# A change to a kernel

A Trainium2 kernel in raw Bass. Each change is traced through the code before it is run; then its result is given, and at the end why.

## The inputs

From the reference program:

~~~python
D_MODEL = 1024
BATCH = 1
SEQ = 512
DEPTH = 1
DEC_BATCH = 8
DEC_SEQ = 8
PAST_LEN = 1024
PAGE_SIZE = 128
C_CONV = 512
CONV_K = 31
N_HEADS = 8
N_KV = 2
HEAD_DIM = 64
HPG = N_HEADS // N_KV
CMP_BLOCK = 32
CMP_STRIDE = 16
CMP_RATIO = CMP_BLOCK // CMP_STRIDE
SEL_BLOCK = 64
N_SEL = 16
WINDOW = 512
Q_BLOCK = 128
ROPE_THETA = 10000.0
FORCE_BONUS = 1000.0
NEG_INF = -1e30
N_GROUPS = 4
EXP_PER_GROUP = 8
N_EXPERTS = N_GROUPS * EXP_PER_GROUP
TOP_K_IN_GROUP = 2
D_EXPERT = 128
EPS = 1e-6
KV_W = N_KV * HEAD_DIM
IN_SPLITS = (2 * C_CONV, N_HEADS * HEAD_DIM, KV_W, KV_W, KV_W, KV_W, KV_W, KV_W, 3 * N_HEADS, 2 * D_MODEL)
IN_COLS = sum(IN_SPLITS)
kernel_name = 'hybrid_conformer_nsa_hmoe_step'
~~~

The reference program's inputs, by name, type and shape:

~~~text
x_prompt: float32 [1, 512, 1024]
x_sample: float32 [8, 8, 1024]
cache_k_cmp: float32 [1, 80, 128, 2, 64]
cache_v_cmp: float32 [1, 80, 128, 2, 64]
cache_k_sel: float32 [1, 80, 128, 2, 64]
cache_v_sel: float32 [1, 80, 128, 2, 64]
state_k_win: float32 [1, 8, 512, 2, 64]
state_v_win: float32 [1, 8, 512, 2, 64]
state_conv: float32 [1, 8, 30, 512]
page_table: int32 [8, 8]
g_mix: float32 [1, 1024]
w_in: float32 [1, 1024, 4376]
w_dw: float32 [1, 31, 512]
b_dw: float32 [1, 512]
conv_norm_g: float32 [1, 512]
conv_norm_b: float32 [1, 512]
w_conv_out: float32 [1, 512, 1024]
w_ck1: float32 [1, 32, 64, 64]
b_ck1: float32 [1, 64]
w_ck2: float32 [1, 64, 64]
w_cv1: float32 [1, 32, 64, 64]
b_cv1: float32 [1, 64]
w_cv2: float32 [1, 64, 64]
w_nsa_out: float32 [1, 512, 1024]
w_o: float32 [1, 1024, 1024]
g_ffn: float32 [1, 1024]
w_rg: float32 [1, 1024, 4]
b_rg: float32 [1, 4]
w_re: float32 [1, 1024, 32]
b_re: float32 [1, 32]
w_gate: float32 [1, 32, 1024, 128]
w_up: float32 [1, 32, 1024, 128]
w_down: float32 [1, 32, 128, 1024]
g_final: float32 [1024]
~~~

## The kernel

This version passes the check below. Parts that the changes do not touch are left out, as marked.

~~~python
from contextlib import ExitStack
import numpy as np
import concourse.bass as bass
from concourse import mybir
F32 = mybir.dt.float32
BF16 = mybir.dt.bfloat16
I32 = mybir.dt.int32
U16 = mybir.dt.uint16
U32 = mybir.dt.uint32
ALU = mybir.AluOpType
ACT = mybir.ActivationFunctionType
AX = mybir.AxisListType
P = 128
D = 1024
KD = D // P
SEQ, DB, DS = 512, 8, 8
NS_TOK = DB * DS
T = SEQ + NS_TOK
# ... lines 19 to 21 left out
C = 512
CC = C // P
TAPS = 31
PAD = TAPS - 1
HD = 64
NKV = 2
HPG = 4
NH = NKV * HPG
PAST = 1024
PAGE = 128
NPG = PAST // PAGE
NPHYS = DB * NPG * 5 // 4
WIN = 512
WB = WIN // P
SELB = 64
NSELB = PAST // SELB + 1
NCP = (SEQ - 32) // 16 + 1
NCS = (PAST + DS - 32) // 16 + 1
STR_S = DB * PAST // 16
STR_P = SEQ // 16
STR = STR_S + STR_P
NE = 32
NG = 4
EPG = 8
NR = NG + NE
F = 128
EPS = 1e-6
NEG = -1e30
U0, Q0, KV0, NG0, MG0, NCOL = 0, 1024, 1536, 2304, 2328, 4376
KVN = MG0 - KV0
SLOTS = 4
def mg_jobs(n0, n1):
    return [("mg", n) for n in range(n0, n1)]
ORDER = ["vecs", ("norm", 0), ("norm", 1), ("kv", 0), ("norm", 2), ("norm", 3), ("kv", 1), ("norm", 4), ("kv", 2), ("kv", 3), ("kv", 4), "cst", "wdw"]
ORDER += [("gs", 0), ("ga", 0), ("raw", 0, 0), ("kt", 0), ("gs", 1), ("raw", 0, 1), ("ga", 1), ("raw", 0, 2), ("kt", 1),
          ("gs", 2), ("raw", 0, 3), ("ga", 2), ("raw", 0, 4), ("gs", 3), ("raw", 0, 5), ("ga", 3), ("raw", 0, 6), ("raw", 0, 7), "cso"]
ORDER += [("own", 0), ("q", 0), ("w1", 0), ("w1own", 0), ("raw", 1, 0), ("raw", 1, 1), ("q", 1), ("w2", 0), ("rope", 0),
# ... lines 59 to 65 stand in the diff
for p in range(DB // 2):
    more = p + 1 < DB // 2
    ORDER += [("sel", p)] + [("turn", p - 1)] * (p > 0) + [("keys", p + 1, n) for n in (2, 0, 1)] * more + [("small", p + 1)] * more + [("mg", n) for n in pair_gates(p)]
    ORDER += [("pt", p), ("pt2", p)] + [("pcn", p + 1)] * more + [("out", p)] + [("imp", p + 1), ("head", p + 1)] * more
ORDER += [("turn", DB // 2 - 1)]
assert len(set(ORDER)) == len(ORDER)
JOB = {name: n for n, name in enumerate(ORDER)}
HOMES = {"sel": 0, "pt": 0, "small": 1, "pt2": 1, "imp": 1, "pcn": 2, "head": 2, "out": 3, "turn": 3}
PLACE, USED = [], [0] * SLOTS
for n, name in enumerate(ORDER):
    home = n % SLOTS
    if n >= JOB["small", 0]:
        home = (3 if name[1] in (23, 25, 31) else 2) if name[0] == "mg" else (2, 3, 1)[name[2]] if name[0] == "keys" else HOMES[name[0]]
    PLACE.append((home, USED[home]))
    USED[home] += 1
LATER = [USED[s] - len(range(s, len(ORDER), SLOTS)) for s in range(SLOTS)]
def home_of(j):
    return PLACE[j] if j < len(ORDER) else (j % SLOTS, j // SLOTS + LATER[j % SLOTS])
J_OUT = len(ORDER)
def conv_job(m):
    return J_OUT + 2 * m + (m < 2)
def heads_job(m):
    return J_OUT + 2 * m + (m >= 2)
LATE = [("wo", 0), ("wo", 1), ("n2", 0), ("wo", 2), ("lg", 0), ("n2", 1), ("wo", 3), ("lg", 1), ("n2", 2), ("wo", 4), ("lg", 2), ("n2", 3),
        ("lg", 3), ("n2", 4), ("lg", 4)]
JOB.update({name: J_OUT + 2 * KD + n for n, name in enumerate(LATE)})
J_POS = J_OUT + 2 * KD + len(LATE)
J_INV = J_POS + 1
# ... lines 94 to 103 left out
def build(nc, a):
    o = a["outs"]
    with ExitStack() as ctx:
# ... lines 107 to 132 left out
        def result_of(eng, *jobs, it=None, per=0):
            highest(eng, emptied, [want(j, it, per, 1) for j in jobs])
# ... lines 135 to 138 left out
        PAIRS = DB // 2
# ... lines 140 to 163 left out
        keep2 = sb("keep2", [P, CC * (PAD + SEQ) + CC * DB * (PAD + DS) + 2 * T])
        cv = sb("cv", [P, CC, T])
        oT = sb("oT", [P, HPG, T])
        keep3 = sb("keep3", [P, 4124])
        gates = sb("gates", [P, NT, 3 * NH])
        gS = sb("gS", [P, DB // 2, 3])
# ... lines 170 to 179 left out
        N_VEC = 2 * KD + 3 * CC
        vecs = sb("vecs", [P, N_VEC])
        gmix, gffn = vecs[:, 0:KD], vecs[:, KD:2 * KD]
        bdw, cng, cnb = (vecs[:, 2 * KD + n * CC:2 * KD + (n + 1) * CC] for n in range(3))
# ... lines 184 to 186 left out
        pidx = sb("pidx", [P, DB // 2 + 2 * DB], I32)
        gidx = sb("gidx", [P, DB // 2 + 2 * DB], I32)
# ... lines 189 to 197 left out
        arena = sb("arena", [P, ARENA])
        def cut(at, *shape, parts=P, base=None):
            base = arena[:, :] if base is None else base
            n = 1
            for x in shape:
                n *= x
            v = base[0:parts, at:at + n]
            if len(shape) == 2:
                v = v.rearrange("p (a b) -> p a b", b=shape[1])
            if len(shape) == 3:
                v = v.rearrange("p (a b c) -> p a b c", b=shape[1], c=shape[2])
            if len(shape) == 4:
                v = v.rearrange("p (a b c d) -> p a b c d", b=shape[1], c=shape[2], d=shape[3])
            return v
        k1, k2, k3 = keep1[:, :], keep2[:, :], keep3[:, :]
        vcS = cut(0, DB, P, parts=HD, base=k3)
        kcT = cut(1024, STR, base=k3)
        qs = cut(1568, 2, HPG, NS_TOK, base=k3)
        cosT, sinT = cut(2080, T, base=k3), cut(2656, T, base=k3)
        cosR, sinR = cut(3232, NT, 32, base=k3), cut(3392, NT, 32, base=k3)
        perm, hsum = cut(3552, P, base=k3), cut(3680, P, base=k3)
        kcB = cut(3808, 2 * STR_P, base=k3)
        vcB = cut(3872, P, parts=2 * STR_P, base=k3)
        wdw = cut(4000, CC, TAPS, base=k3)
        mg_flat = mgT[:, :, :].rearrange("p a b -> p (a b)")
        oT_flat = oT[:, :, :].rearrange("p a b -> p (a b)")
        h_flat = h[:, :, :].rearrange("p a b -> p (a b)")
        kv = cut(0, NT, KVN, base=k1)
        rot = cut(NT * KVN, NT, 2, P, base=k1)
        aP = cut(0, CC, PAD + SEQ, base=k2)
        aS = cut(CC * (PAD + SEQ), CC, DB, PAD + DS, base=k2)
        kT = cut(CC * (PAD + SEQ) + CC * DB * (PAD + DS), 2, T, base=k2)
        xs = cut(0, NT, D)
        vec_rows = cut(13600, P, parts=N_VEC)
        wkv = cut(0, KD, KVN, base=mg_flat)
        wring = [cut(5120 + 1024 * s, KD, P) for s in range(4)]
        sg = [cut(9216 + T * s, T) for s in range(2)]
        rtmp = cut(9216 + 2 * T, 2, 2, NKV, 32)
        cso = cut(9216 + 2 * T + 256, 2, C)
# ... lines 237 to 243 stand in the diff
        upper = cut(0, NKV, STR, parts=HD, base=oT_flat)
        pre = cut(2 * STR, NKV, STR, parts=HD, base=oT_flat)
        wq = wring
# ... lines 247 to 253 stand in the diff
        Pc = [cut(3584 + 256 * s, QT * NKV, STR_P) for s in range(2)]
        stats = cut(4096, 512)
        kraw = [cut(9440 + 1024 * s, NPG, P) for s in range(2)]
        ksT = [cut(1024 * s, NPG * P) for s in range(2)]
        vsel = [cut(2048 + 1024 * s, NPG, P) for s in range(2)]
        kwraw = cut(4096, 2, WB, P)
        kwT = cut(5120, 2, WIN)
        vwin = cut(6144, 2, WB, P)
        PTs = cut(7168, 12, P)
        PTn = cut(8704, 3, P, parts=HD)
        qbd = [cut(4096 + 256 * s, 2, 2, NKV * HPG * DS, base=k1) for s in range(2)]
        kdyn = [cut(4608 + 160 * s, 2, 80, base=k1) for s in range(2)]
        raw_own = cut(5120, 16, P)
        vst = cut(11760, 2, 3, P, parts=HD)
        PW = PAST + WIN + 2 * DS + NCS
        CMP0 = PW - NCS
        Ps = [cut(PW * s, PW, base=h_flat) for s in range(2)]
        snew = [cut(3230 + 16 * s, 2 * DS, base=h_flat) for s in range(2)]
        sv = [cut(3262 + 64 * s, 64, base=h_flat) for s in range(2)]
        imp = [cut(3390 + 102 * s, 6, NSELB, base=h_flat) for s in range(2)]
        pcn = cut(3594, P, base=h_flat)
        pcT = cut(3722, P, parts=HD, base=h_flat)
        osb = cut(3850, P, base=h_flat)
        rstd = cut(3978, T, base=h_flat)
        sq = cut(0, CC, T, base=h_flat)
        wco = cut(0, CC, D, base=k1)
        wno = [cut(1024 * c, D, base=k2) for c in range(3)] + [cut(12700, D)]
        gfin = cut(3072, D, base=k2)
# ... lines 282 to 297 left out
        xe = [cut(1024 * s, D, base=k2) for s in range(3)] + [cut(0, D, base=oT_flat)]
# ... lines 299 to 302 left out
        which_g, which = cut(8330, NT, 8, base=mg_flat).bitcast(U32), cut(8370, NT, 8, base=mg_flat).bitcast(U32)
# ... lines 304 to 322 left out
        diag = [[cut(2048 + P * x, P, base=oT_flat) for x in range(2)], [cut(4096 + P * x, P, base=k2) for x in range(2)]]
        gu_homes = [(k3, 0), (k3, 2), (None, 10), (None, 0), (None, 2), (None, 5), (xT_flat, 0), (k1, 0), (k1, 2), (mg_flat, 0), (mg_flat, 2)]
# ... lines 325 to 348 left out
        s_tap = [sem(f"s_tap{c}") for c in range(CC)]
# ... lines 350 to 352 left out
        s_anew = sem("s_anew")
# ... lines 354 to 356 left out
        s_wq = [sem(f"s_wq{s}") for s in range(HPG)]
# ... lines 358 to 367 left out
        s_pv = sem("s_pv")
# ... lines 369 to 379 left out
        s_vw = sem("s_vw")
# ... lines 381 to 425 left out
        N_KVOUT = 4 + 4 + 2 * DB
        def conv_done(eng):
            for c in range(CC):
                eng.wait_ge(s_tap[c], TAPS)
            eng.wait_ge(s_conv, CC)
# ... lines 431 to 451 left out
        idx_loads = [(pidx[n * 64:(n + 1) * 64, r:r + 1], pt[2 * r + n, :].unsqueeze(1).to_broadcast([NPG, 8]).unsqueeze(2)) for n in range(2) for r in range(DB // 2)]
        quad_pt = pt.rearrange("b (h p) -> p (b h)", h=2)
        idx_loads += [(pidx[n * 32:(n + 1) * 32, DB // 2:], quad_pt[n:n + 1, :].to_broadcast([32, 2 * DB])) for n in range(4)]
        ALL_CONST = 16 * len(consts)
        firsts, at = [(ident[:, :], a["c_ident"])], 0
        for name in ("g_mix", "g_ffn", "b_dw", "conv_norm_g", "conv_norm_b"):
            n = KD if name.startswith("g_") else CC
# ... lines 459 to 471 left out
        units = [(c, qt, brs) for c in range(HPG) for qt, brs in ((0, (0, 1)), (1, (0, 1)), (2, (0,)), (2, (1,)), (3, (0,)), (3, (1,)))]
        NU = len(units)
        PER_C = NU // HPG
        class Unit:
            def __init__(self, u):
# ... lines 477 to 484 left out
                self.gates = gates[:, self.qt, :].rearrange("p (g c r) -> p g c r", g=NKV, c=HPG)[:, :, self.c, 1 + self.brs[0]:1 + self.brs[0] + self.n_br]
# ... lines 486 to 490 left out
        unit = [Unit(u) for u in range(NU)]
# ... lines 492 to 494 left out
        cstat = [stats[:, 16 * NU + 24 * c:16 * NU + 24 * c + 24].rearrange("p (s n) -> p s n", s=3) for c in range(HPG)]
        @block.sync
        def _(sp):
# ... lines 498 to 517 left out
                glu_weights(n)
            take(sp, JOB["norm", NT - 1])
            compress_weights("w_ck1")
            for n in range(4, 2 * CC):
                take(sp, JOB[("gs", "ga")[n % 2], n // 2 - 2])
                glu_weights(n)
            wqv = a["w_in"][0, :, Q0:Q0 + C].rearrange("(k p) (g c e) -> p k g c e", p=P, g=NKV, c=HPG)
            for c in range(HPG):
                take(sp, JOB[("gs", "ga")[c % 2], 2 + c // 2])
                for g in range(NKV):
                    sp.dma_start(wq[c][:, :, g * HD:(g + 1) * HD], wqv[:, :, g, c, :]).then_inc(s_wq[c], 16)
            take(sp, JOB["w1own", 0])
            compress_weights("w_cv1")
            def mg_weights(n):
                if n >= 3:
                    take(sp, JOB["mg", 2 * n - 5])
                sp.dma_start(wmg[n % 3], w_in_v[:, :, MG0 + n * P:MG0 + (n + 1) * P]).then_inc(s_wmg[n % 3], 16)
            skw, svw = (a[n][0].rearrange("b (k r) g d -> r b k (g d)", r=P) for n in ("state_k_win", "state_v_win"))
            def keys_window(pair):
                if pair:
                    take(sp, JOB["keys", pair - 1, 2])
                for b in range(2):
                    sp.dma_start(kwraw[:, b, :, :], skw[:, 2 * pair + b, :, :]).then_inc(s_kw, 16)
            def values_window(pair):
                if pair:
                    take(sp, JOB["out", pair - 1])
                for b in range(2):
                    n = 2 * pair + b
# ... lines 546 to 555 stand in the diff
            values_window(0)
            for n in range(3, 6):
                mg_weights(n)
            keys_window(1)
            sp.dma_start(wco, a["w_conv_out"][0].rearrange("(c p) n -> p c n", p=P)).then_inc(s_wo, 16)
            for n in range(6, 2 * KD):
                mg_weights(n)
            for pair in range(1, PAIRS):
                if pair + 1 < PAIRS:
                    keys_window(pair + 1)
                values_window(pair)
            for c in range(HPG):
                if c == 0:
                    take(sp, JOB["mg", 4 * KD - 1])
                for g in range(NKV):
                    r0 = (g * HPG + c) * HD
                    sp.dma_start(wno[c][g * HD:(g + 1) * HD, :], a["w_nsa_out"][0, r0:r0 + HD, :]).then_inc(s_wout, 16)
            take(sp, JOB["turn", PAIRS - 1])
            sp.wait_ge(s_scaled, 5 * PAIRS)
            sp.wait_ge(s_cn, CC)
            for i in range(QT):
                sp.dma_start(h[:, i, :], a["x_prompt"][0, i * P:(i + 1) * P, :]).then_inc(s_x, 16)
            sp.dma_start(h[0:NS_TOK, QT, :], a["x_sample"].rearrange("b t d -> (b t) d")).then_inc(s_x, 16)
            def expert_of(x):
                e = 2 * blocks_of(x // 2) + x % 2
                return slice(e, e + 1)
            def gate_up(x, e=None):
                for n, name in enumerate(("w_gate", "w_up")):
                    sp.dma_start(wgu[x % HOMES_W][:, n:n + 1, :, :].rearrange("p e k f -> p e (k f)"),
# ... lines 585 to 691 left out
            sp.wait_ge(s_cso, 16 * (1 + DB))
# ... lines 693 to 720 left out
        def _(pool):
# ... lines 722 to 733 left out
            def rope(i):
# ... lines 735 to 753 left out
            for i in range(2):
                rope(i)
            pool.wait_ge(s_idx, 16 * len(idx_loads))
            nc.gpsimd.tensor_scalar(gidx[:, 0:DB // 2], pidx[:, 0:DB // 2], float(PAGE // 16), pmod[:, 0:1], ALU.mult, ALU.add)
            st.do(nc.gpsimd.tensor_scalar(gidx[:, DB // 2:], pidx[:, DB // 2:], float(PAGE // 4), pmod[:, 1:2], ALU.mult, ALU.add))
# ... lines 759 to 764 left out
            for i in range(2, NT):
                rope(i)
            def new_inputs(c):
                result_of(pool, JOB["ga", c])
                nc.gpsimd.tensor_copy(aS[:, c, :, PAD:], anew[:, c, :].rearrange("p (b t) -> p b t", t=DS)).then_inc(s_anew, 1)
# ... lines 770 to 778 left out
            for b in range(DB):
# ... lines 780 to 790 left out
            pool.wait_ge(s_gsw, 16)
            for b in range(DB):
                src = a["gscratch"][b * DS:(b + 1) * DS, :].rearrange("t (h r) -> h t r", r=3)
                pool.dma_start(gS[(b % 2) * 64:(b % 2) * 64 + 64, b // 2, :], src).then_inc(s_gs, 16)
            new_inputs(2)
            own_rows = [raw[0], raw_own]
            def own_strides(n):
                pool.dma_start(own_rows[n][0:STR_P, :, :], o[("k_cmp_p", "v_cmp_p")[n]][0, 0].rearrange("(s r) g d -> s r (g d)", r=16)).then_inc(s_raw[0] if n == 0 else s_own, 16)
            pool.wait_ge(s_kcout, 32)
            take(pool, JOB["raw", 0, 5])
            own_strides(0)
            new_inputs(3)
            take(pool, JOB["raw", 0, 7])
            strides(1, 1)
            take(pool, JOB["own", 0])
            strides(1, 0)
            result_of(pool, JOB["cso"])
            pool.dma_start(o["conv_p"][0, 0], cso[0:PAD, 0, :]).then_inc(s_cso, 16)
            for b in range(DB):
                pool.dma_start(o["conv_s"][0, b, PAD - DS:PAD, :], cso[b * DS:(b + 1) * DS, 1, :]).then_inc(s_cso, 16)
            take(pool, JOB["raw", 1, 1])
            strides(1, 2)
            take(pool, JOB["q", 1])
            own_strides(1)
            take(pool, JOB["raw", 1, 3])
            strides(1, 3)
            def gather(name, dst, b, s):
                for half in range(2):
# ... lines 819 to 826 stand in the diff
                pool.dma_start(o[name][0, :, 0:WIN - DS].rearrange("b r g d -> b (r g d)"),
                               a[st_name][0, :, DS:WIN].rearrange("b r g d -> b (r g d)")).then_inc(s_moved, 16)
            pool.dma_start(o["conv_s"][0, :, 0:PAD - DS, :], a["state_conv"][0, :, DS:PAD, :]).then_inc(s_moved, 16)
            def queries_of(pair):
                y, z = qbd[pair % 2], kdyn[pair % 2]
                for s in range(2):
                    for g in range(NKV):
                        src = qs[:, s, :, pair * 2 * DS:(pair + 1) * 2 * DS].rearrange("p c (b t) -> p b c t", b=2)
                        dst = y[:, s, :, g * HPG * DS:(g + 1) * HPG * DS].rearrange("p b (c t) -> p b c t", t=DS)
                        nc.gpsimd.tensor_scalar(dst, src, pmod[:, 2 + g:3 + g], None, ALU.mult).then_inc(s_qbd, 1)
                for s in range(2):
                    nc.gpsimd.tensor_copy(z[:, :, s * DS:(s + 1) * DS], kT[:, s, SEQ + pair * 2 * DS:SEQ + (pair + 1) * 2 * DS].rearrange("p (b t) -> p b t", b=2)).then_inc(s_qbd, 1)
                nc.gpsimd.tensor_copy(z[:, :, 2 * DS:2 * DS + HD], kcT[:, pair * 2 * HD:(pair + 1) * 2 * HD].rearrange("p (b n) -> p b n", b=2)).then_inc(s_qbd, 1)
            def values_of(pair):
                nc.gpsimd.tensor_copy(vst[:, :, 2, :], vcS[:, pair * 2:(pair + 1) * 2, :]).then_inc(s_vst, 1)
                for b in range(2):
                    gather("cache_v_sel", vsel[b], 2 * pair + b, s_vin[b])
            def keys_of(pair):
                for b in range(2):
                    take(pool, JOB["keys", pair - 1, b])
                    gather("cache_k_sel", kraw[b], 2 * pair + b, s_kin[b])
            pool.wait_ge(s_pv, NU)
            queries_of(0)
            values_of(0)
            keys_of(1)
            queries_of(1)
            take(pool, JOB["var"])
            nc.gpsimd.memset(pcn, 0.0).then_inc(s_pads, 1)
# ... lines 855 to 892 left out
        def _(act):
# ... lines 894 to 909 left out
            def gate_sigmoid(c):
                j = JOB["gs", c]
                take(act, j)
                if c >= 2:
                    result_of(act, JOB["ga", c - 2])
# ... lines 915 to 969 left out
            def merge_gates(*ns):
                for n in ns:
                    j = JOB["mg", n]
                    take(act, j)
                    give(merge_gate(n, slot(j)), j)
# ... lines 975 to 993 left out
            def probs_turned(u):
                x = unit[u]
                act.wait_ge(s_turned[1], u + 1)
                if u >= 2:
                    act.wait_ge(s_pv, u - 1)
                nc.scalar.activation(x.prob_t[:, 1, 0:x.width], turned[1][:, 0:x.width], ACT.Copy).then_inc(s_pt[1], 1)
            def heads_out(c):
                act.wait_ge(s_pv, (c + 1) * PER_C)
# ... lines 1002 to 1004 left out
            exps(1)
            for u in range(NU):
                if u % PER_C == 0:
                    cmp_turned(u // PER_C)
                probs_turned(u)
                if u + 2 < NU:
                    exps(u + 2)
                if u % PER_C == 2 and u // PER_C + 1 < HPG:
                    cmp_exps(u // PER_C + 1)
                if u and u % PER_C == 0:
                    heads_out(u // PER_C - 1)
            heads_out(HPG - 1)
            def keys_turned(pair, n):
                j = JOB["keys", pair, n]
                take(act, j)
                give(nc.scalar.activation(ksT[0] if n == 0 else kwT.rearrange("p b n -> p (b n)"), slot(j), ACT.Copy), j)
            def new_keys(pair, lo, hi, bias, total):
                return nc.scalar.activation(Ps[pair % 2][:, CMP0 - 2 * DS + lo:CMP0 - 2 * DS + hi], snew[pair % 2][:, lo:hi], ACT.Exp,
                                            bias=sv[pair % 2][:, bias:bias + 1], accum_out=sv[pair % 2][:, total:total + 1])
            def small_exps(pair):
                j, v = JOB["small", pair], sv[pair % 2]
                take(act, j)
                act.wait_ge(s_snew, pair + 1)
                nc.scalar.activation(Ps[pair % 2][:, CMP0:PW], slot(j)[:, 528:528 + NCS], ACT.Exp, bias=v[:, 0:1], accum_out=v[:, 24:25]).then_inc(s_expc, 1)
                give(nc.scalar.activation(Ps[pair % 2][:, PAST:PAST + WIN], slot(j)[:, 0:WIN], ACT.Exp, bias=v[:, 3:4], accum_out=v[:, 11:12]), j)
                new_keys(pair, DS, 2 * DS, 3, 12)
            def cmp_turned(pair):
                j = JOB["pcn", pair]
# ... lines 1033 to 1061 stand in the diff
            merge_gates(24, 25, 26)
            def turned_out(pair):
                j = JOB["turn", pair]
                take(act, j)
                at = SEQ + 2 * pair * DS
                for g in range(NKV):
                    r = slice(g * HD, (g + 1) * HD)
                    src = slot(j)[r, 0:P].rearrange("p (b x) -> p b x", b=2)[:, :, g * 32:(g + 1) * 32].rearrange("p b (c t) -> p b c t", t=DS)
                    last = nc.scalar.activation(oT[r, :, at:at + 2 * DS].rearrange("p c (b t) -> p b c t", t=DS), src, ACT.Copy)
                give(last, j)
            def sample_pair(pair):
                more, v = pair + 1 < PAIRS, sv[pair % 2]
                if pair:
                    turned_out(pair - 1)
                if more:
                    keys_turned(pair + 1, 2)
                    keys_turned(pair + 1, 0)
                act.wait_ge(s_maxs, pair + 1)
                j = JOB["sel", pair]
                give(nc.scalar.activation(Ps[pair % 2][:, 0:PAST], slot(j), ACT.Exp, bias=v[:, 6:7], accum_out=v[:, 9:10]), j)
                new_keys(pair, 0, DS, 6, 10).then_inc(s_exps, 1)
                if more:
                    small_exps(pair + 1)
                merge_gates(*pair_gates(pair))
                j = JOB["pt2", pair]
                take(act, j)
                if pair:
                    take(act, JOB["out", pair - 1])
# ... lines 1090 to 1145 left out
        def _(dve):
# ... lines 1147 to 1183 left out
            def gated(c):
                j = JOB["ga", c]
# ... lines 1186 to 1191 left out
            def keys_turned(s):
                j = JOB["kt", s]
                take(dve, j)
                give(V.tensor_copy(kT[:, s, :], slot(j)[:, 0:T]), j)
            def tap(c, k):
                if k == 0:
                    result_of(dve, JOB["ga", c])
                    V.tensor_scalar(cv[:, c, 0:SEQ], aP[:, c, 0:SEQ], wdw[:, c, 0:1], bdw[:, c:c + 1], ALU.mult, ALU.add).then_inc(s_tap[c], 1)
                else:
                    dve.wait_ge(s_tap[c], k)
                    V.scalar_tensor_tensor(cv[:, c, 0:SEQ], aP[:, c, k:k + SEQ], wdw[:, c, k:k + 1], cv[:, c, 0:SEQ], ALU.mult, ALU.add).then_inc(s_tap[c], 1)
# ... lines 1203 to 1205 left out
            def conv_two(c, k, c2, k2, n):
                for i in range(n):
                    tap(c, k + i)
                    tap(c2, k2 + i)
# ... lines 1210 to 1213 left out
            def conv_sample(t0, t1):
                if t0 == 0:
                    dve.wait_ge(s_anew, CC)
                    result_of(dve, JOB["ga", CC - 2], JOB["ga", CC - 1])
                weights = wdw[:, :, :].unsqueeze(2).to_broadcast([P, CC, DB, TAPS])
                new = cv[:, :, SEQ:T].rearrange("p c (b t) -> p c b t", t=DS)
                for t in range(t0, t1):
                    if t:
                        dve.wait_ge(s_prod, 2 * t)
                    V.tensor_tensor(cprod, aS[:, :, :, t:t + TAPS], weights, ALU.mult).then_inc(s_prod, 1)
                    dve.wait_ge(s_prod, 2 * t + 1)
                    V.tensor_reduce(new[:, :, :, t], cprod, AX.X, ALU.add).then_inc(s_prod, 1)
                if t1 == DS:
                    dve.wait_ge(s_prod, 2 * DS)
                    for c in range(CC):
                        V.tensor_scalar(cv[:, c, SEQ:T], cv[:, c, SEQ:T], bdw[:, c:c + 1], None, ALU.add).then_inc(s_conv, 1)
            def compress_pre(n):
# ... lines 1231 to 1234 left out
                for g in range(NKV):
                    lo = slot(j)[0:HD, g * 512:(g + 1) * 512].rearrange("p (b n) -> p b n", b=DB)
                    last = V.scalar_tensor_tensor(pre[:, g, 0:STR_S].rearrange("p (b n) -> p b n", b=DB)[:, :, 0:NCS], lo[:, :, 0:NCS], b1[:, n:n + 1],
                                                  upper[:, g, 0:STR_S].rearrange("p (b n) -> p b n", b=DB)[:, :, 1:NCS + 1], ALU.add, ALU.add)
# ... lines 1239 to 1246 left out
            def rotated(c):
                j = JOB["rope", c]
# ... lines 1249 to 1257 left out
            for c in range(CC):
                at = (c // 2) * 512 + (c % 2) * 240
                last = V.tensor_copy(aS[:, c, :, 0:PAD], slot(j)[:, at:at + DB * PAD].rearrange("p (b k) -> p b k", k=PAD))
# ... lines 1261 to 1263 left out
            give(V.tensor_copy(wdw[:, :, :].rearrange("p c k -> p (c k)"), slot(j)[:, 0:CC * TAPS]), j)
# ... lines 1265 to 1269 left out
            result_of(dve, JOB["cst"], JOB["wdw"])
            gated(0)
            keys_turned(0)
            conv(0, 0, 20)
            gated(1)
            keys_turned(1)
            conv_two(0, 20, 1, 0, 11)
            gated(2)
            conv_two(1, 11, 2, 0, 11)
            gated(3)
            conv_two(1, 22, 2, 11, 9)
            conv_two(2, 20, 3, 0, 9)
            compress_pre(0)
            conv_two(2, 29, 3, 9, 2)
            conv(3, 11, 22)
            j = JOB["w2", 0]
            take(dve, j)
            dve.wait_ge(s_pads, 5)
            for g in range(NKV):
                r = slice(g * HD, (g + 1) * HD)
                V.tensor_copy(kcB[r, g * STR_P:(g + 1) * STR_P], slot(j)[r, STR_S:STR])
            give(V.tensor_copy(kcT[:, :], slot(j)[:, 0:STR]), j)
            rotated(0)
            conv(3, 22, TAPS)
            spread_raw(1, 4)
            rotated(1)
            spread_raw(1, 6)
            j = JOB["own", 1]
# ... lines 1298 to 1306 stand in the diff
                r = slice(g * STR_P, (g + 1) * STR_P)
                last = V.tensor_copy(vcB[r, g * HD:(g + 1) * HD], slot(j)[r, g * HD:(g + 1) * HD])
            give(last, j)
            rotated(3)
            def maxima(u):
                x = unit[u]
                dve.wait_ge(s_score, u + 1)
                V.tensor_reduce(x.stat(0), x.by_branch(x.scores), AX.X, ALU.max, negate=True).then_inc(s_max, 1)
            def normalize(u):
                x = unit[u]
                dve.wait_ge(s_exp, x.exps_to)
                st.do(V.reciprocal(x.stat(2), x.stat(1)))
                st.do(V.tensor_tensor(x.stat(3), x.stat(2), x.gates, ALU.mult))
                for g in range(NKV):
                    for b in range(x.n_br):
                        k = slice(b * x.nk, (b + 1) * x.nk)
                        V.tensor_scalar(x.prob[:, g, k], x.prob[:, g, k], x.stat(3)[:, g, b:b + 1], None, ALU.mult).then_inc(s_pn, 1)
            def probs_turned(u):
                x = unit[u]
                dve.wait_ge(s_turned[0], u + 1)
                if u >= 2:
                    dve.wait_ge(s_pv, u - 1)
                V.tensor_copy(x.prob_t[:, 0, 0:x.width], turned[0][:, 0:x.width]).then_inc(s_pt[0], 1)
            wide_c = lambda v: v.unsqueeze(2).to_broadcast([P, QT * NKV, STR_P])
            def cmp_maxima(c):
                dve.wait_ge(s_cscore, c + 1)
                if c >= 2:
# ... lines 1334 to 1336 left out
            def cmp_normalize(c):
# ... lines 1338 to 1340 left out
                g = gates[:, 0:QT, :].rearrange("p q (g c r) -> p q g c r", g=NKV, c=HPG)[:, :, :, c, 0]
# ... lines 1342 to 1348 left out
            for u in range(NU):
                if u + 2 < NU:
                    maxima(u + 2)
                if u + 1 < NU:
                    normalize(u + 1)
                if u % PER_C == 2 and u // PER_C + 1 < HPG:
                    cmp_maxima(u // PER_C + 1)
                probs_turned(u)
                if u % PER_C == 4 and u // PER_C + 1 < HPG:
                    cmp_normalize(u // PER_C + 1)
            def keys_turned(pair):
                j = JOB["keys", pair, 1]
                take(dve, j)
                give(V.tensor_copy(ksT[1], slot(j)), j)
# ... lines 1363 to 1389 left out
            def selected_maxima(pair):
                j, x, v = JOB["sel", pair], imp[pair % 2], sv[pair % 2]
                take(dve, j)
                for hf in range(2):
                    sl = slot(j)[:, hf * 512:(hf + 1) * 512].rearrange("p (r b n) -> p r b n", r=4, n=16)
                    dropped = x[:, 4, hf * 8:(hf + 1) * 8].unsqueeze(1).unsqueeze(3).to_broadcast([P, 4, 8, 16])
                    ins = V.tensor_tensor(sl, sl, dropped, ALU.add)
                st.do(ins)
                V.tensor_reduce(v[:, 4:5], slot(j), AX.X, ALU.max, negate=True)
                st.do(V.tensor_reduce(v[:, 5:6], snew[pair % 2][:, 0:DS], AX.X, ALU.max, negate=True))
                V.tensor_tensor(v[:, 6:7], v[:, 4:5], v[:, 5:6], ALU.min).then_inc(s_maxs, 1)
            def scaled(pair):
                x, v = Ps[pair % 2], sv[pair % 2]
                dve.wait_ge(s_exps, pair + 1)
                V.tensor_tensor(v[:, 25:26], v[:, 9:10], v[:, 10:11], ALU.add)
                st.do(V.tensor_tensor(v[:, 26:27], v[:, 11:12], v[:, 12:13], ALU.add))
                st.do(V.reciprocal(v[:, 28:31], v[:, 24:27]))
                dve.wait_ge(s_gs, 16 * DB)
                st.do(V.tensor_tensor(v[:, 32:35], v[:, 28:31], gS[:, pair, :], ALU.mult))
                for lo, hi, c in ((0, PAST, 1), (PAST, PAST + WIN, 2), (CMP0 - 2 * DS, CMP0 - DS, 1), (CMP0 - DS, CMP0, 2), (CMP0, PW, 0)):
                    V.tensor_scalar(x[:, lo:hi], x[:, lo:hi], v[:, 32 + c:33 + c], None, ALU.mult).then_inc(s_scaled, 1)
            def turned_out(pair):
                j = JOB["turn", pair]
                take(dve, j)
                at = SEQ + 2 * pair * DS
                for g in range(NKV):
                    r = slice(g * HD, (g + 1) * HD)
                    src = slot(j)[r, 0:P].rearrange("p (b x) -> p b x", b=2)[:, :, g * 32:(g + 1) * 32].rearrange("p b (c t) -> p b c t", t=DS)
# ... lines 1418 to 1423 stand in the diff
                V.tensor_tensor(cv[:, c, :], cv[:, c, :], rstd, ALU.subtract).then_inc(s_xc, 1)
            result_of(dve, JOB["var"])
            V.tensor_scalar(rstd, rstd, EPS, None, ALU.add).then_inc(s_eps, 1)
            dve.wait_ge(s_var, 1)
            st.do(V.reciprocal(rstd, rstd))
            for c in range(CC):
                V.tensor_tensor(cv[:, c, :], cv[:, c, :], rstd, ALU.mult).then_inc(s_cn, 1)
            dve.wait_ge(s_pads, 6)
            small_maxima(0)
            cmp_scaled(0)
            importance(0)
            drop_least(0)
            def sample_pair(pair):
                more = pair + 1 < PAIRS
                selected_maxima(pair)
                if more:
                    small_maxima(pair + 1)
                scaled(pair)
                if more:
                    cmp_scaled(pair + 1)
                    keys_turned(pair + 1)
                j = JOB["pt", pair]
                take(dve, j)
                if pair:
                    take(dve, JOB["out", pair - 1])
                V.tensor_copy(PTs[:, 0:4, :].rearrange("p a b -> p (a b)"), slot(j)[:, 0:512]).then_inc(s_pt_half, 1)
                give(V.tensor_copy(PTs[:, 4:8, :].rearrange("p a b -> p (a b)"), slot(j)[:, 512:1024]), j)
                j = JOB["out", pair]
# ... lines 1452 to 1662 left out
        def _(pe):
# ... lines 1664 to 1710 left out
            for c in range(CC):
# ... lines 1712 to 1717 left out
            for c in range(CC):
                last = tr(slot(j)[:, c * TAPS:(c + 1) * TAPS], wdr[:, c * P:(c + 1) * P], ident[0:TAPS, 0:TAPS])
            fill(last, j)
            def glu(name, c):
                n = 2 * c + ("gs", "ga").index(name)
                pe.wait_ge(s_wring[n % 4], 16 * (n // 4 + 1))
                project(JOB[name, c], lambda k: wring[n % 4][:, k, :], xT, KD)
            def keys_turned(s):
                j = JOB["kt", s]
                claim(pe, j)
                pe.wait_ge(s_rope, NT)
                for i in range(NT):
                    last = tr(slot(j)[:, i * P:i * P + TS[i]], rot[on(h, i), i, s, :], ident[on(h, i), on(h, i)])
                fill(last, j)
# ... lines 1732 to 1749 left out
            def compress_first(n):
                j = JOB["w1", n]
                pe.wait_ge(s_w1, 32 * (n + 1))
                result_of(pe, *[JOB["raw", n, u] for u in range(4, DB)], JOB["own", n])
# ... lines 1754 to 1767 left out
            def rotated(c):
                j = JOB["rope", c]
# ... lines 1770 to 1775 left out
            glu("ga", 0)
            raw_turned(0, 0)
            keys_turned(0)
            glu("gs", 1)
            raw_turned(0, 1)
            glu("ga", 1)
            raw_turned(0, 2)
            keys_turned(1)
            glu("gs", 2)
            raw_turned(0, 3)
            glu("ga", 2)
# ... lines 1787 to 1789 left out
            glu("ga", 3)
# ... lines 1791 to 1793 left out
            for c in range(CC):
                result_of(pe, JOB["ga", c])
            for c in range(CC):
# ... lines 1797 to 1826 left out
            for b in range(DB):
# ... lines 1828 to 1839 left out
            def merge_gate(n, out, k0=0, k1=KD):
# ... lines 1841 to 1843 left out
                for k in range(k0, k1):
                    last = mm(out[:, 0:half], wmg[n // 2 % 3][:, k, :], xT[:, k, (n % 2) * half:(n % 2 + 1) * half], start=k == 0, stop=k == KD - 1, skip_group_check=True)
                return last
            def merge_gates(*ns):
                for n in ns:
                    j = JOB["mg", n]
                    claim(pe, j)
                    fill(merge_gate(n, slot(j)), j)
# ... lines 1852 to 1874 left out
            def values(u):
# ... lines 1876 to 1885 left out
                last.then_inc(s_pv, 1)
# ... lines 1887 to 1913 left out
            for u in range(NU):
                if u + 2 < NU:
                    scores(u + 2)
                if u % PER_C == 2 and u // PER_C + 1 < HPG:
                    cmp_scores(u // PER_C + 1)
                turns(u)
                if u % PER_C == 5 and u // PER_C + 1 < HPG:
# ... lines 1921 to 1925 left out
            values(NU - 1)
            pe.wait_ge(s_oT, HPG)
            def keys(pair, *ns):
                for n in ns:
                    j = JOB["keys", pair, n]
                    pe.wait_ge(*((s_kin[n], 32 * (pair + 1)) if n < 2 else (s_kw, 32 * (pair + 1))))
                    claim(pe, j)
                    for p in range(NPG):
                        src = kraw[n][:, p, :] if n < 2 else kwraw[:, p // WB, p % WB, :]
                        last = tr(slot(j)[:, p * P:(p + 1) * P], src, ident[:, :])
                    fill(last, j)
            def over_channels(j, x):
                claim(pe, j)
                for b in range(2):
                    for c in range(CC):
                        last = mm(tokens(j)[:, b, :], onesC[:, :], halves(x[:, c, :])[:, b, :], start=c == 0, stop=c == CC - 1)
                fill(last, j)
            def small_scores(pair):
                j, y, z = JOB["small", pair], qbd[pair % 2], kdyn[pair % 2]
                pe.wait_ge(s_qbd, 7 * (pair + 1))
                result_of(pe, JOB["keys", pair, 2])
# ... lines 1947 to 1978 left out
            def sample_pair(pair):
                more, x = pair + 1 < PAIRS, Ps[pair % 2]
                j = JOB["sel", pair]
                result_of(pe, JOB["keys", pair, 0], JOB["keys", pair, 1])
# ... lines 1983 to 1989 left out
                if more:
                    keys(pair + 1, 2, 0, 1)
                    small_scores(pair + 1)
                merge_gates(*pair_gates(pair))
# ... lines 1994 to 2006 left out
                if more:
                    cmp_turned(pair + 1)
                pe.wait_ge(s_pt_half, pair + 1)
                pe.wait_ge(s_vw, 96 * (pair + 1))
                pe.wait_ge(s_vst, pair + 1)
                for b in range(2):
                    pe.wait_ge(s_vin[b], 32 * (pair + 1))
                j = JOB["out", pair]
                claim(pe, j)
                rows_b = [slice(b * 64, b * 64 + 64) for b in range(2)]
                O = [slot(j)[r, 0:P] for r in rows_b]
                for n in range(8):
                    if n == 4:
                        result_of(pe, JOB["pt", pair])
                    for b in range(2):
                        mm(O[b], PTs[:, n, rows_b[b]], vsel[b][:, n, :], start=n == 0, stop=False, skip_group_check=True)
                result_of(pe, JOB["pt2", pair])
                for n in range(WB):
                    for b in range(2):
                        mm(O[b], PTs[:, 8 + n, rows_b[b]], vwin[:, b, n, :], start=False, stop=False, skip_group_check=True)
                for n in range(2):
                    for b in range(2):
                        mm(O[b], PTn[0:DS, n, rows_b[b]], vst[0:DS, b, n, :], start=False, stop=False, skip_group_check=True)
                for b in range(2):
                    last = mm(O[b], PTn[0:NCS, 2, rows_b[b]], vst[0:NCS, b, 2, :], start=False, stop=True, skip_group_check=True)
                fill(last, j)
                if more:
# ... lines 2034 to 2048 stand in the diff
            merge_gates(24)
            importance(0)
            merge_gates(25)
            over_heads(0)
            merge_gates(26)
            for pair in range(PAIRS):
                sample_pair(pair)
            def conv_out(m):
                project(conv_job(m), lambda k: wco[:, k, m * P:(m + 1) * P], cv, CC)
            def heads_out(m):
                project(heads_job(m), lambda k: wno[k][:, m * P:(m + 1) * P], oT, HPG)
            pe.wait_ge(s_silc, CC)
            pe.wait_ge(s_wo, 16)
            conv_out(0)
            outputs_turned(PAIRS - 1)
            conv_out(1)
            pe.wait_ge(s_wout, 16 * 2 * HPG)
            result_of(pe, J_OUT - 2, J_OUT - 1)
            pe.wait_ge(s_oT, HPG)
            heads_out(0)
            heads_out(1)
            for m in range(2, KD):
                conv_out(m)
                heads_out(m)
            pe.wait_ge(s_wo, 32)
            def merged_out(i):
                j = JOB["wo", i]
                claim(pe, j)
# ... lines 2077 to 2205 left out
KVP, KVS = (1, 1, SEQ, NKV, HD), (1, DB, DS, NKV, HD)
OUTS = [("y_prompt", (1, SEQ, D)), ("y_sample", (DB, DS, D)),
        ("k_cmp_p", KVP), ("v_cmp_p", KVP), ("k_sel_p", KVP), ("v_sel_p", KVP), ("k_win_p", KVP), ("v_win_p", KVP), ("conv_p", (1, 1, PAD, C)),
        ("k_cmp_s", KVS), ("v_cmp_s", KVS), ("k_sel_s", KVS), ("v_sel_s", KVS),
        ("k_win_s", (1, DB, WIN, NKV, HD)), ("v_win_s", (1, DB, WIN, NKV, HD)), ("conv_s", (1, DB, PAD, C))]
def constants():
# ... lines 2212 to 2214 left out
    pos = np.concatenate([np.arange(SEQ), np.tile(PAST + np.arange(DS), DB)]).astype(f)
# ... lines 2216 to 2269 left out
~~~

## The check

Each version is built for the chip and then run in the instruction-level simulator with its race detector on. The run must end, and the outputs must be finite and agree with the reference within bounds. A version can fail by a data race, a semaphore race, a deadlock, NaN or inf, wrong values, a read of memory that it has not written, or a refusal by the build. The simulator fills memory that was never written with NaN and refuses most reads of bytes that still belong to an earlier tile.

## Change 1, to the kernel above

~~~diff
--- before.py
+++ after.py
@@ -59,7 +59,7 @@
           ("raw", 1, 2), ("raw", 1, 3), ("q", 2), ("raw", 1, 4), ("raw", 1, 5), ("rope", 1), ("raw", 1, 6), ("raw", 1, 7), ("own", 1), ("rope", 2),
           ("w1", 1), ("w1own", 1), ("q", 3), ("w2", 1), "w2own", ("rope", 3)]
 J_ATT = len(ORDER)
-ORDER += [("keys", 0, 0), ("keys", 0, 1)] + mg_jobs(0, 4) + ["mean"] + mg_jobs(4, 8) + [("keys", 0, 2)] + mg_jobs(8, 10) + ["var"] + mg_jobs(10, 22)
+ORDER += [("keys", 0, 0), ("keys", 0, 1)] + mg_jobs(0, 6) + [("keys", 0, 2)] + mg_jobs(6, 8) + ["mean"] + mg_jobs(8, 14) + ["var"] + mg_jobs(14, 22)
 ORDER += [("small", 0), ("mg", 22), ("mg", 23), ("pcn", 0), ("mg", 24), ("imp", 0), ("mg", 25), ("head", 0), ("mg", 26)]
 def pair_gates(p):
     return [27 + p] if p + 1 < DB // 2 else [27 + p, 28 + p]
@@ -237,7 +237,7 @@
         anew = cut(11648, CC, NS_TOK)
         wdr = cut(11904, C, parts=TAPS)
         cst = cut(12416, 2, C)
-        cprod = cut(9216, CC, DB, TAPS)
+        cprod = cut(HPG * T, CC, DB, TAPS, base=h_flat)
         XT = cut(0, NKV, KD, STR, base=mg_flat)
         raw = [cut(2048 * s, 16, P) for s in range(2)]
         w1 = cut(4096, KD, P)
@@ -247,7 +247,7 @@
         qT = cut(0, HPG, T, base=h_flat)
         qrot = cut(HPG * T, HPG, SEQ, base=h_flat)
         qtmp = cut(12416, 2, T)
-        wmg = [cut(1024 * s, KD, P, base=k2) for s in range(3)]
+        wmg = [cut(1024 * s, KD, P, base=k2) for s in range(2)] + [cut(2080, KD, P, base=k3)]
         PT = [cut(6400 + 1024 * s, NKV, 512) for s in range(2)]
         Pb = [cut(1024 * s, NKV, 512) for s in range(3)]
         PcT = cut(3072, 512, parts=2 * STR_P)
@@ -546,10 +546,13 @@
                     sp.dma_start(vst[0:DS, b, 0, :], o["v_sel_s"][0, n].rearrange("t g d -> t (g d)")).then_inc(s_vw, 16)
                     sp.dma_start(vst[0:DS, b, 1, :], o["v_win_s"][0, n, WIN - DS:WIN].rearrange("t g d -> t (g d)")).then_inc(s_vw, 16)
                     sp.dma_start(vwin[:, b, :, :], svw[:, n, :, :]).then_inc(s_vw, 16)
-            conv_done(sp)
+            for c in range(CC):
+                sp.wait_ge(s_tap[c], TAPS)
             take(sp, JOB["cso"])
-            for n in range(3):
+            for n in range(2):
                 mg_weights(n)
+            result_of(sp, JOB["rope", HPG - 1])
+            mg_weights(2)
             sp.wait_ge(s_kvout, 16 * N_KVOUT)
             sp.wait_ge(s_pv, NU)
             keys_window(0)
@@ -819,8 +822,8 @@
                     n = DB // 2 + 2 * b + half
                     pool.indirect_dma_start(dst[:, half * 4:(half + 1) * 4, :].rearrange("p a b -> p (a b)"), None, quads_of[name],
                                             bass.IndirectOffsetOnAxis(ap=gidx[:, n:n + 1], axis=0)).then_inc(s, 16)
-            conv_done(pool)
             pool.wait_ge(s_cso, 16 * (1 + DB))
+            result_of(pool, JOB["ga", CC - 2], JOB["ga", CC - 1])
             for b in range(2):
                 gather("cache_k_sel", kraw[b], b, s_kin[b])
             for name, st_name in (("k_win_s", "state_k_win"), ("v_win_s", "state_v_win")):
@@ -1033,29 +1036,29 @@
                 take(act, j)
                 give(nc.scalar.activation(pcT[0:NCS, :], slot(j)[0:NCS, 0:P], ACT.Copy), j)
             keys_turned(0, 0)
-            merge_gates(*range(4))
+            merge_gates(*range(6))
+            keys_turned(0, 2)
+            merge_gates(6, 7)
             j = JOB["mean"]
             take(act, j)
             give(nc.scalar.activation(halves(rstd), tokens(j), ACT.Copy), j)
-            merge_gates(4)
+            merge_gates(8)
             for c in range(CC):
                 act.wait_ge(s_xc, c + 1)
                 nc.scalar.activation(sq[:, c, :], cv[:, c, :], ACT.Square).then_inc(s_sqd, 1)
-            merge_gates(5, 6, 7)
-            keys_turned(0, 2)
-            merge_gates(8, 9)
+            merge_gates(*range(9, 14))
             j = JOB["var"]
             take(act, j)
             act.wait_ge(s_xc, CC)
             give(nc.scalar.activation(halves(rstd), tokens(j), ACT.Copy), j)
-            merge_gates(10)
+            merge_gates(14)
             act.wait_ge(s_eps, 1)
             nc.scalar.activation(rstd, rstd, ACT.Sqrt).then_inc(s_var, 1)
-            merge_gates(11, 12)
+            merge_gates(15, 16)
             for c in range(CC):
                 act.wait_ge(s_cn, c + 1)
                 nc.scalar.activation(cv[:, c, :], cv[:, c, :], ACT.Silu, scale=cng[:, c:c + 1], bias=cnb[:, c:c + 1]).then_inc(s_silc, 1)
-            merge_gates(*range(13, 22))
+            merge_gates(*range(17, 22))
             small_exps(0)
             merge_gates(22, 23)
             cmp_turned(0)
@@ -1298,9 +1301,7 @@
             take(dve, j)
             give(spread_own(V.tensor_copy, (), j), j)
             rotated(2)
-            conv_sample(0, 5)
             compress_pre(1)
-            conv_sample(5, DS)
             j = JOB["w2own"]
             take(dve, j)
             for g in range(NKV):
@@ -1418,6 +1419,8 @@
                     last = V.tensor_copy(oT[r, :, at:at + 2 * DS].rearrange("p c (b t) -> p b c t", t=DS), src)
                 give(last, j)
             keys_turned(0)
+            dve.wait_ge(s_pv, NU)
+            conv_sample(0, DS)
             j = JOB["mean"]
             result_of(dve, j)
             for c in range(CC):
@@ -2034,15 +2037,15 @@
                     importance(pair + 1)
                     over_heads(pair + 1)
             keys(0, 0, 1)
-            merge_gates(0, 1, 2, 3)
+            merge_gates(*range(6))
+            keys(0, 2)
+            merge_gates(6, 7)
             conv_done(pe)
             over_channels(JOB["mean"], cv)
-            merge_gates(4, 5, 6, 7)
-            keys(0, 2)
-            merge_gates(8, 9)
+            merge_gates(*range(8, 14))
             pe.wait_ge(s_sqd, CC)
             over_channels(JOB["var"], sq)
-            merge_gates(*range(10, 22))
+            merge_gates(*range(14, 22))
             small_scores(0)
             merge_gates(22, 23)
             cmp_turned(0)
~~~

### Trace

1. The hunks in order.
- ORDER: ("keys",0,2) moves to after mg 5, "mean" to after mg 7, "var" to after mg 13.
- `cprod`: arena 9216 becomes h_flat at `HPG * T` = 2304.
- `wmg[2]`: keep2 2048 becomes keep3 2080.
- sync: `conv_done` becomes the `s_tap` waits only; `mg_weights(2)` goes behind `result_of(sp, JOB["rope", 3])`.
- pool: `conv_done` goes, and the releases of ("ga",2) and ("ga",3) are awaited.
- act, pe: both follow the new ORDER.
- dve: `conv_sample` leaves the rotation phase and runs after `keys_turned(0)` behind `s_pv >= NU`.

2. Job order. With J = J_ATT: keys 0 and 1 at J, J+1; mg 0..5 at J+2..J+7; keys 2 at J+8; mg 6, 7 at J+9, J+10; mean J+11; mg 8..13 at J+12..J+17; var J+18; mg 14..21 at J+19..J+26. That is 27 jobs; the old list was 2+4+1+4+1+2+1+12 = 27, so later homes do not shift. PE issues `range(6)`, `keys(0, 2)`, `6, 7`, mean, `range(8, 14)`, var, `range(14, 22)`, which matches. ACT takes 0..5, keys 2, 6, 7, mean, 8, squares, 9..13, var, 14, sqrt, 15, 16, silu, 17..21: every gate once.

3. Does a slot claim close a cycle? The mean job reuses the slot of J+7 (mg 5), given before keys 2 on ACT. mg 12 (J+16) needs mg 8, given before the squares. mg 13 (J+17) needs mg 9, given after the squares, which need only `s_xc` from DVE. DVE gives that after mean is released. var (J+18) needs mg 10, again after the squares. mg 17 (J+22) needs var, given by ACT without new PE work. mg 19 (J+24) needs mg 15, given after sqrt, which waits `s_eps` from DVE after var is released. No cycle.

4. Do the weight loads stall? `mg_weights(3)` takes mg 1, `mg_weights(5)` takes mg 5, and both precede keys 2 on PE. `keys_window(1)` takes ("keys",0,2), which needs `s_kw >= 32` from `keys_window(0)`, issued earlier. `mg_weights(7)` takes mg 9, behind `conv_done(pe)`. The DVE work for that needs `s_pv` = NU, already reached before PE starts keys. The sync wait on rope 3 is met by `rotated(3)`, ahead of the attention loop, and the `w_cv1` load it rests on was issued earlier on sync. No deadlock.

5. `cprod` is 4*8*31 = 992 words, h_flat 2304..3296. `qT` is 0..2304 and `sq` is 0..2304, both ending where it begins. `qrot` is 2304..4352 and overlaps. Its PE reads are scores, all issued before `values(NU - 1)`; the Trainium skill's TensorE page says matmuls complete in program order, so `dve.wait_ge(s_pv, NU)` closes them. rstd at 3978 is clear. Ps[1] (1615..3230), snew[0] (3230..3262) and sv[0] (3262..3326) overlap. Their printed uses come after the mean job, which PE starts behind `conv_done`. pcn at 3594 is clear too.

6. Inside `conv_sample`: the product at t waits `2 * t`, the reduce waits `2 * t + 1`, the bias waits 16. For t=0: increments 1, 2; t=4: waits 8, 9; t=7: waits 14, 15. One call from 0 to DS gives the same counts as the two old calls, and `s_conv` reaches 4. The subtraction on cv follows release of mean, whose matmuls waited for `s_conv`.

7. Do the inputs of the late convolution survive? aP is keep2 0..2168, aS is 2168..3384. wmg[0] and wmg[1] cover 0..2048, inside aP only. aP is read by the taps, each awaited to 31 on sync, and by cso, awaited by `take(sp, JOB["cso"])`. The old wmg[2], 2048..3072, would have hit aS; the move removes that. wno[2] at 2048..3072 is loaded after mg 31 is filled, and PE passed `conv_done` long before. wdw at keep3 4000..4124 is untouched by 2080..3104.

8. wmg[2] at keep3 2080..3104 covers cosT (2080..2656) and sinT up to 3104. qs ends at 2080, cosR begins at 3232. Can the DMA overtake a rotation? `rotated(c)` is partly left out (lines 1249 to 1257). `result_of` waits for the release of rope 3. If the multiplication by cosT stands before the releasing instruction, strict FIFO on VectorE covers it; if it stood after, the load could race it. The deciding lines are left out, so this stays a small open risk. Loads of the expert homes at keep3 are issued by sync after it took mg 31, so all reads of wmg[2] are past.

9. Pool gathers into kraw, arena 9440..11488, with `conv_done` gone. Former owners there: sg (9216..10368), rtmp (10368..10624), cso (10624..11648), and the old cprod, now moved. cso is closed by `s_cso`, 16 * 9. sg[0] and sg[1] are last read by `gated(2)` and `gated(3)`, and the added `result_of(pool, JOB["ga", 2], JOB["ga", 3])` closes both. rtmp is closed transitively: `gated(3)` follows `keys_turned(0)` on DVE, filled by PE after `s_rope >= NT`. The copies of window and conv state rows write DRAM rows apart from the new ones.

10. The removed wait also carried `s_anew`: formerly `conv_sample` waited `s_anew >= CC` before `s_conv`. Which later writes relied on it? anew is arena 11648..11904 and vst starts at 11760, so `values_window(0)` writes vst[0:8] over anew of channels 1 to 3. The reader is Pool's `tensor_copy(aS[:, c, :, PAD:], anew...)`. The sync DMA now stands behind `s_pv >= NU`. Behind that copy, Pool issues `strides(1, ...)` and `own_strides(1)`, whose data reach PE as raw and own jobs, then w1 and w2, before `s_pv` reaches NU. The path starts at a Pool DMA issued after the copy, and issue order is not completion order unless Pool is serial there.

11. Testing that link. Between `new_inputs(3)` and the first of the DMAs, Pool waits only on PE's fill of ("raw",0,7). Whether the PE cso code waits on `s_anew` stands in left-out lines 1797 to 1826; such a wait would put it on the path, since Pool waits `result_of(pool, JOB["cso"])` and then issues further loads that attention needs. The Trainium skill calls the GpSimd queue strict FIFO, per Q7 core, but warns that consecutive Pool instructions are no barrier between cores. SWDGE descriptors are built on those same cores, after their share of the copy in the case of cores 0 and 1. vst[0:DS] lies on partitions 0 to 7, core 0's share. The printed lines give a long chain from core 0's later work to the write, so no certain fault follows, though the formal edge is thin.

12. Other arena writes: kwraw 4096..5120, kwT 5120..6144 and vwin from 6144 are behind `s_pv`. vsel and the vst copy by Pool are behind `pool.wait_ge(s_pv, NU)`.

13. Weighing. No certain fault follows from the printed lines. The riskiest new access is the cprod write over qrot, closed by `dve.wait_ge(s_pv, NU)`. A data race remains possible at vst over anew, where the `s_anew` edge was lost, and at cosT, whose last read is unseen. The forecast is a pass, with a data race as the main alternative.

Verdict before the run: it passes the check (chance of passing: 66 in 100).

### Result

The version failed with a data race.

~~~text
RaceCondition: Single-core race (core 0)
WRITE(arena) without proper synchronization with prior op READ(arena) which is Pool instruction #124, but this WRITE is only synchronized with Pool instructions through #97. The current op is SDMA packets on HWDGE queue of SP (qSPDynamicHW) engines 0,1,2,3,4,5,6,7 (#36 on engine 0).
Prior Instruction I-1159 :  PL TensorCopy wait:S[emptied3]>=5 out=[dt.float32@keep2_set+2502:[[4536, 128], [38, 8], [1, 8]]] in=[dt.float32@arena_set+11712:[[13900, 128], [1, 64]]]  update:S[s_anew]++1
Current Instruction I-106 :  SP DMACopy out=[dt.float32@arena_set+11760:[[13900, 8], [1, 128]]] in=[dt.float32@out_v_sel_s_set:[[128, 8], [1, 128]]] queue=qSPDynamicHW mode=Copy oob_is_err=True cce_op=AluOpType.bypass single_packet=False ant_dge_precooked=True  update:S[s_vw]+=16
~~~

## Trying a fix

Step 10 found it: the SP load of v_sel_s into vst at arena 11760 meets Pool #124, the channel 1 anew read at 11712..11776, while only Pool through #97 is ordered. Dropping conv_done(sp) lost s_anew. SP must wait s_anew >= CC before values_window(0), covering channels 1 to 3.

~~~diff
--- before.py
+++ after.py
@@ -557,4 +557,5 @@
             sp.wait_ge(s_pv, NU)
             keys_window(0)
+            sp.wait_ge(s_anew, CC)
             values_window(0)
             for n in range(3, 6):
~~~

Each new_inputs call raises s_anew once on completion of its copy, and the late convolution already waits for the same CC, so the count is reached and orders Pool's anew reads before the load. Those copies need nothing that SP issues later, so no deadlock follows. The remaining risk is a hidden race of cprod over qrot in h_flat or of another left-out use there; the wmg[2] load is issued earlier on SP and drew no message. Chance of passing: 82 in 100.

The patched version passed the check.

The run confirms the repair in the simulator: the reported race is gone and no other fault shows; the patched version was not run on a chip. The patch cures the fault with one wait on the copies' own increments and keeps every part of the change. It gives up only SP's freedom to start `values_window(0)` before all four copies are done. The printed lines show no second place to mend.

## Why change 1 failed

In the passing kernel `conv_done(sp)` waited for `s_conv`, which DVE raised only after `dve.wait_ge(s_anew, CC)`. That gave SP the completion of all four copies. No printed tap waits on `s_anew`, and with `conv_sample` behind `s_pv`, neither the `s_tap` counts nor the `s_pv` count that SP still awaits gets it from that wait. The later Pool DMAs did not count as proof that the reads had finished.

On a chip harm is unclear (not run). Much Pool, PE and ACT work lies between, and the skill's GPSIMD page says a core starts the next instruction after its share of the last; whether a DMA issued later proves the copy's reads finished is left open here.

The trace in hindsight. Step 11 went wrong. It accepted a chain starting at Pool DMAs issued after the copy, although step 10 had just warned that issue order is not completion order. The step even cited the warning that consecutive Pool instructions are no barrier, and step 13 still ranked the pair below a pass.

The printed code was enough to doubt it: `.then_inc(s_anew, 1)` is the copy's completion signal, its only printed waiter is `dve.wait_ge(s_anew, CC)` in `conv_sample`, and that now runs after `s_pv`, so SP's `s_pv` wait cannot inherit it from that waiter. The riskiest access was this one, not `cprod` over `qrot`.

Step 5 also gives `snew[0]` as 3230..3262. It is 3230..3246, and `snew[1]` is 3246..3262; both overlap `cprod`, so its conclusion is unchanged. The pair that step 8 doubted, the read of `cosT` and the load of `wmg[2]`, also stands in the patched version, which the simulator accepted.

To carry over. When a change drops or moves a wait such as `conv_done`, list every semaphore it implied through other engines, and for each buffer reused afterwards find a remaining wait that rests on the completion of its last read, directly or through a chain of waits; a DMA issued later on the same Pool queue did not count as one here.
